# A change to a kernel

A Trainium2 kernel in Tile for eight cores. Each change is traced through the code before it is run; then its result is given, and at the end why.

## The inputs

From the reference program:

~~~python
D_MODEL = 1024
BATCH = 1
SEQ = 1024
DEPTH = 1
ML_WIDTH = D_MODEL // 2
ML_HEADS = 4
ML_HEAD_DIM = ML_WIDTH // ML_HEADS
ML_CHUNK = 128
G_WIDTH = D_MODEL // 4
G_HEADS = 4
G_HEAD_DIM = G_WIDTH // G_HEADS
G_CHUNK = 128
C_WIDTH = D_MODEL // 4
C_GROUPS = 4
CONV_WIDTH = 31
MIX_WIDTH = ML_WIDTH + G_WIDTH + C_WIDTH
P_IN = 4 * ML_WIDTH + 2 * ML_HEADS + 2 * G_WIDTH + 2 * C_WIDTH
N_EXPERTS = 16
N_GROUPS = 4
EXPERTS_PER_GROUP = N_EXPERTS // N_GROUPS
TOP_K = 2
D_EXPERT = D_MODEL // 2
DEEPNORM_ALPHA = (2.0 * DEPTH) ** 0.25
DEEPNORM_BETA = (8.0 * DEPTH) ** -0.25
LN_EPS = 1e-5
kernel_name = "hybrid_mlstm_gmlp_conv_groupmoe_deepnorm"
~~~

The reference program's inputs, by name, type and shape, before any split over the cores:

~~~text
x: bfloat16 [1, 1024, 1024]
w_in: bfloat16 [1, 1024, 3080]
b_in: bfloat16 [1, 3080]
mlstm_norm_w: bfloat16 [1, 512]
gmlp_norm_w: bfloat16 [1, 256]
gmlp_norm_b: bfloat16 [1, 256]
gmlp_ws: bfloat16 [1, 4, 128, 128]
gmlp_bs: bfloat16 [1, 4, 128]
conv_w: bfloat16 [1, 31, 256]
conv_b: bfloat16 [1, 256]
conv_norm_w: bfloat16 [1, 256]
conv_norm_b: bfloat16 [1, 256]
w_out: bfloat16 [1, 1024, 1024]
ln1_w: bfloat16 [1, 1024]
ln1_b: bfloat16 [1, 1024]
router_w: bfloat16 [1024, 16]
router_b: bfloat16 [16]
w_gate: bfloat16 [1, 16, 1024, 512]
w_up: bfloat16 [1, 16, 1024, 512]
w_down: bfloat16 [1, 16, 512, 1024]
ln2_w: bfloat16 [1, 1024]
ln2_b: bfloat16 [1, 1024]
~~~

## The kernel

This version passes the check below. Parts that the changes do not touch are left out, as marked.

~~~python
from concourse import bass, mybir
from concourse.libnrt import PhysicalAddress, get_dma_mask_from_physical, logical_to_physical_core_id
BF = mybir.dt.bfloat16
F32 = mybir.dt.float32
U32 = mybir.dt.uint32
I32 = mybir.dt.int32
ALU = mybir.AluOpType
ACTF = mybir.ActivationFunctionType
AX = mybir.AxisListType
ALPHA = 2.0 ** 0.25
GROUPS = [list(range(8))]
BIG = 1.0e30
def input_shard_spec():
    half = (None, None, None, "hbm")
    return {"w_gate": half, "w_up": half, "w_down": (None, None, "hbm", None)}
def bc(ap, shape):
    return ap.to_broadcast(shape)
def kernel(tc, ins, outs):
    build(tc, ins, outs, None)
def build(tc, ins, outs, stage):
    nc = tc.nc
    gp = nc.gpsimd
    V_, A_, T_ = nc.vector, nc.scalar, nc.tensor
# ... lines 24 to 27 left out
    SYNC = mybir.DependencyInfo(mybir.DependencyClass.Sync, mybir.DependencyReason.DATA)
    from contextlib import ExitStack
    ctx = ExitStack()
    with ctx:
        cst = ctx.enter_context(tc.sbuf_pool(name="cst", bufs=1))
        wk = ctx.enter_context(tc.sbuf_pool(name="wk", bufs=1))
# ... lines 34 to 36 left out
        def psum(shape, dt=F32, name="ps"):
            return ps.tile(shape, dt, name=name, tag="ps")
        def psum_y(shape, dt=F32):
            return py_.tile(shape, dt, name="py", tag="py")
        def gate(dmas, after):
            for d in dmas:
                tc.add_manual_dep(d.ins, after.ins.name, SYNC, reason="load order")
        gmark = cst.tile([1, 16], F32, name="gmark")
        def mark_after_last(j):
            return gp.memset(gmark[:, j:j + 1], 0.0)
        st = wk.tile([128, 8, 536], BF, name="st", tag="YA")
        gr = wk.tile([128, 8, 18], F32, name="gr")
        xall = tc.dram_tile([8, 128, 1024], BF, name="xall")
        xhalf = [xall[:, :, hf * 512:(hf + 1) * 512] for hf in range(2)]
        block = ExitStack()
        cc = block.enter_context(tc.collective(replica_groups=GROUPS, shared_outs=[st[:], gr[:]] + xhalf, sems=4))
        def gather_all(j, dst, src, **kw):
            inc = cc.remote_dma_broadcast_einops(dst, src, remote_sem=cc.sems[j], **kw)
            cc.wait_inc(cc.sems[j], inc, acquire=[dst])
        wz = cst.tile([128, 512], BF, name="wz")
        V_.memset(wz[:], 0.0)
        def warm(n, ap=None):
            ap = wz[:] if ap is None else ap
            p = psum([128, 512])
            for _ in range(n):
                T_.matmul(p[:, 0:ap.shape[-1]], lhsT=wz[:, 0:128], rhs=ap, start=True, stop=True)
        idf = cst.tile([128, 128], F32, name="idf")
        idb = cst.tile([128, 128], BF, name="idb")
# ... lines 65 to 69 left out
        xo = wk.tile([128, 1024], BF, name="xo")
        xh = wk.tile([32, 1024], BF, name="xh", tag="XH")
        brow = cst.tile([128, 3080], BF, name="brow")
        cw_r = cst.tile([31, 256], BF, name="cw_r")
        wif = wk.tile([128, 8, 8], BF, name="wif")
# ... lines 75 to 83 left out
        wk_ = wk.tile([128, 8, 512], BF, name="wk_", tag="A1")
        wv_ = wk.tile([128, 8, 512], BF, name="wv_", tag="A2")
        wqc = wk.tile([128, 2, 8, 512], BF, name="wqc", tag="B")
        wq_, wc_ = wqc[:, 0], wqc[:, 1]
        wgm = wk.tile([128, 8, 512], BF, name="wgm", tag="YB")
        w_out = wk.tile([128, 8, 1024], BF, name="w_out", tag="D")
        w_ov = ins["w_out"][0].rearrange("(k p) c -> p k c", p=128)
        def wload(t, c0, n=512):
            return nc.sync.dma_start(out=t, in_=w_in[:, :, c0:c0 + n])
        wload(wk_[:], 512)
        wload(wv_[:], 1024)
        cb_row = cst.tile([128, 256], BF, name="cb_row")
        gp.memset(cb_row[:], 0.0)
        nc.sync.dma_start(out=cb_row[0:1, :], in_=ins["conv_b"][:, :])
        bs_r = cst.tile([128, 128], BF, name="bs_r")
        gp.memset(bs_r[:], 0.0)
        nc.sync.dma_start(out=bs_r[0:4, :], in_=ins["gmlp_bs"][0])
        bq4 = cst.tile([128, 128], BF, name="bq4")
# ... lines 102 to 105 left out
        rowv = wk.tile([128, 2048], BF, name="rowv", tag="WD")
# ... lines 107 to 109 left out
        onesb = cst.tile([128, 160], BF, name="onesb")
        V_.memset(onesb[:], 0.0)
        V_.memset(onesb[0:1, :], 1.0)
        onesf = cst.tile([128, 128], F32, name="onesf")
        V_.memset(onesf[:], 1.0)
        one1 = cst.tile([1, 1], F32, name="one1")
        V_.memset(one1[:], 1.0)
        epst = cst.tile([128, 1], F32, name="epst")
        V_.memset(epst[:], 1e-5 / (ALPHA * ALPHA))
        nhalf = cst.tile([128, 4], F32, name="nhalf")
        V_.memset(nhalf[:], -0.5)
        vx = wk.tile([128, 4, 130], BF, name="vx")
        V_.memset(vx[:, :, 128:130], 1.0)
        cmk = cst.tile([128, 8, 8], F32, name="cmk")
        V_.memset(cmk[:], 1.0)
        rst = cst.tile([128, 32], F32, name="rst")
        V_.memset(rst[:], 1.0)
        V_.memset(rst[:].rearrange("p (h r) -> p h r", r=8)[:, :, 0:1], 0.0)
        itf = wk.tile([128, 2, 12], F32, name="itf")
# ... lines 129 to 131 left out
        triu = cst.tile([128, 128], F32, name="triu")
# ... lines 133 to 136 left out
        bigm = cst.tile([128, 128], F32, name="bigm")
        V_.tensor_scalar(bigm[:], triu[:], -BIG, BIG, ALU.mult, ALU.add)
        ida = cst.tile([128, 2, 128], BF, name="ida")
        V_.tensor_scalar(ida[:, 0], idf[:], 1.1875, None, ALU.mult)
        V_.tensor_scalar(ida[:, 1], idf[:], ALPHA - 1.1875, None, ALU.mult)
        maskr = cst.tile([128, 1, 8], F32, name="maskr")
        V_.tensor_copy(maskr[:], cmk[:, bass.ds(pid_v, 1), :])
        pen = cst.tile([128, 1, 8], F32, name="pen")
        V_.tensor_scalar(pen[:], maskr[:], BIG, -BIG, ALU.mult, ALU.add)
        def iota(shape, pattern, mult, base=0, dt=F32, name="io"):
            t = cst.tile(shape, dt, name=name)
            gp.iota(t[:], pattern=pattern, base=base, channel_multiplier=mult, allow_small_or_imprecise_dtypes=True)
            return t
        io128 = iota([128, 128], [[1, 128]], 0, dt=BF, name="io128")
# ... lines 151 to 155 left out
        thx = cst.tile([128, 11, 3], F32, name="thx")
        W4 = cst.tile([128, 8, 4], F32, name="W4")
        gp.iota(W4[:, :, 0:1], pattern=[[0, 8], [0, 1]], base=0, channel_multiplier=1, allow_small_or_imprecise_dtypes=True)
        gp.iota(W4[:, :, 1:2], pattern=[[128, 8], [0, 1]], base=0, channel_multiplier=0, allow_small_or_imprecise_dtypes=True)
        onesq = cst.tile([128, 128], BF, name="onesq")
        ncum = cst.tile([128, 128], BF, name="ncum")
        f16 = cst.tile([128, 16], BF, name="f16")
        foldw = cst.tile([128, 8, 128], BF, name="foldw")
        pm = {nt: cst.tile([128, 128], F32, name="pm%d" % nt) for nt in (1, 2)}
        def pool_constants():
            gp.tensor_scalar(thx[:], thr[:], 1024.0, 0.5, ALU.is_ge, ALU.mult)
            gp.tensor_tensor(thr[:], thr[:], thx[:], ALU.add)
            gp.memset(onesq[:], 1.0)
            gp.memset(ncum[:], 0.0)
            gp.affine_select(out=ncum[:], in_=ncum[:], compare_op=ALU.is_ge, fill=-1.0, base=-1,
                             pattern=[[1, 128]], channel_multiplier=-1)
        def pool_constants2():
# ... lines 173 to 176 left out
            for m in range(8):
                gp.tensor_copy(foldw[:, m, m * 16:(m + 1) * 16], f16[:])
            for nt in (1, 2):
                nq = 8 // nt
                if nt > 1:
                    gp.memset(pm[nt][:], 0.0)
                for b in range(nt):
                    q = slice(b * nq * 16, (b + 1) * nq * 16)
                    gp.tensor_scalar(pm[nt][q, q].rearrange("p (n a) -> p n a", a=16),
                                     bc(f16[q].unsqueeze(1), [nq * 16, nq, 16]), 1.0 / nq, None, ALU.mult)
        def rstd_of(var_ap, eps, n, name):
            t = wk.tile([128, n], F32, name=name)
            V_.tensor_scalar(t[:], var_ap, eps, None, ALU.add)
            gp.tensor_tensor(t[:], t[:], nhalf[:, 0:n], ALU.pow)
            return t
        cwT = cst.tile([128, 2, 31], F32, name="cwT")
# ... lines 193 to 196 left out
        diag = wk.tile([128, 2, 32, 128], BF, name="diag", tag="C")
        def diag_pool(g, j0):
            n = min(4, 31 - j0)
            gp.tensor_tensor(diag[:, g, j0:j0 + n], bc(idb[:].unsqueeze(1), [128, n, 128]),
                             bc(cwT[:, g, j0:j0 + n].unsqueeze(2), [128, n, 128]), ALU.mult)
        dj = iter(range(20))
        def diag_dve(n):
            for _ in range(n):
                j = next(dj, None)
                if j is not None:
                    V_.tensor_scalar(diag[:, 1, j], idb[:], cwT[:, 1, j:j + 1], None, ALU.mult)
# ... lines 208 to 211 left out
        xT = wk.tile([128, 8, 160], BF, name="xT")
# ... lines 213 to 227 left out
        def bias(p, b0, n):
            T_.matmul(p[:], lhsT=onesb[:, 0:128], rhs=brow[:, b0:b0 + n], start=True, stop=False)
        bias(p_if, 2048, 8)
        def proj(p, wt, c0, n, ks=range(8)):
            for k in ks:
                T_.matmul(p[:], lhsT=xT[:, k, 32:160], rhs=wt[:, k, c0:c0 + n], start=False, stop=(k == 7))
        proj(p_if, wif, 0, 8)
        def k_mm(ks):
            for k in ks:
                T_.matmul(p_k[:], lhsT=xT[:, k, 32:160], rhs=wk_[:, k, :], start=False, stop=(k == 7))
        bias(p_k, 512, 512)
        k_mm(range(0, 4))
        ifs = wk.tile([128, 8], F32, name="ifs")
        V_.tensor_copy(ifs[:], p_if[:])
        nab = wk.tile([128, 4], F32, name="nab")
        V_.scalar_tensor_tensor(nab[:], ifs[:, 4:8], -1.0, ifs[:, 4:8], ALU.mult, ALU.min)
        ex = wk.tile([128, 4], F32, name="ex")
        A_.activation(ex[:], nab[:], ACTF.Exp)
        ln = wk.tile([128, 4], F32, name="ln")
        A_.activation(ln[:], ex[:], ACTF.Ln, bias=1.0)
        diag_dve(3)
        lf = wk.tile([128, 4], F32, name="lf")
        V_.scalar_tensor_tensor(lf[:], ifs[:, 4:8], 0.0, ln[:], ALU.min, ALU.subtract)
        pb = psum([128, 8])
        T_.matmul(pb[:, 0:4], lhsT=triu[:], rhs=lf[:], start=True, stop=True)
        T_.matmul(pb[:, 4:8], lhsT=onesf[:], rhs=lf[:], start=True, stop=True)
        k_mm(range(4, 6))
        diag_dve(2)
        rcol = wk.tile([128, 4], F32, name="rcol")
        V_.tensor_sub(rcol[:], ifs[:, 0:4], pb[:, 0:4])
        pR = psum([128, 4, 128])
        for h in range(4):
            T_.matmul(pR[:, h, :], lhsT=bc(rcol[:, h:h + 1], [128, 128]), rhs=idf[:], start=True, stop=True)
        k_mm(range(6, 8))
        bg = wk.tile([128, 8], F32, name="bg")
        V_.tensor_copy(bg[:], pb[:])
        snd = wk.tile([128, 536], BF, name="snd")
# ... lines 265 to 267 left out
        ksb = wk.tile([128, 512], BF, name="ksb")
# ... lines 269 to 273 left out
        cm = wk.tile([128, 4, 128], F32, name="cm", tag="CM")
        for h in range(4):
            V_.tensor_tensor_scan(cm[:, h, :], pR[:, h, :], onesf[:], -3.0e38, ALU.max, ALU.bypass)
        wls = wk.tile([128, 4], F32, name="wls")
        V_.tensor_sub(wls[:], rcol[:], cm[:, :, 127])
        wl = wk.tile([128, 4], F32, name="wl")
        A_.activation(wl[:], wls[:], ACTF.Exp)
        V_.tensor_add(sc8[:, 0:4], bg[:, 4:8], cm[:, :, 127])
        kw = wk.tile([128, 4, 128], BF, name="kw")
# ... lines 283 to 286 left out
        kT = wk.tile([128, 4, 128], BF, name="kT")
# ... lines 288 to 290 left out
        for hf in range(2):
            pc = psum([128, 2, 130])
            for j in range(2):
                h = hf * 2 + j
                T_.matmul(pc[:, j, :], lhsT=kw[:, h], rhs=vx[:, h, :], start=True, stop=True)
            (V_.tensor_copy if hf == 0 else A_.copy)(sndv[:, hf * 2:hf * 2 + 2, :], pc[:])
        mT = wk.tile([128, 4, 128], F32, name="mT", tag="MT")
        V_.tensor_tensor(mT[:], cm[:], bc(bigm[:].unsqueeze(1), [128, 4, 128]), ALU.add)
        ET = wk.tile([128, 4, 128], F32, name="ET", tag="ET")
        def et(h):
            A_.activation(ET[:, h, :], mT[:, h, :], ACTF.Exp, bias=rcol[:, h:h + 1], scale=-1.0)
# ... lines 302 to 305 left out
        rw = cst.tile([128, 8, 16], BF, name="rw")
        wo_ = wk.tile([128, 8, 512], BF, name="wo_", tag="A1")
        late = [nc.sync.dma_start(out=rw[:], in_=ins["router_w"].rearrange("(k p) e -> p k e", p=128))]
        def vload(key, n):
            t = cst.tile([128, n], BF, name="v_" + key)
            src = ins[key][:].unsqueeze(0) if key == "router_b" else ins[key][:, :]
            late.append(nc.sync.dma_start(out=t[:], in_=bc(src, [128, n])))
            return t[:]
        cnw, cnb = vload("conv_norm_w", 256), vload("conv_norm_b", 256)
        ws_r = cst.tile([128, 4, 128], BF, name="ws_r")
        late.append(nc.sync.dma_start(out=ws_r[:], in_=ins["gmlp_ws"][0].rearrange("h t s -> t h s")))
        gp.affine_select(out=ws_r[:], in_=ws_r[:], compare_op=ALU.is_ge, fill=0.0, base=0,
                         pattern=[[0, 4], [-1, 128]], channel_multiplier=1)
        late.append(wload(wgm[:], 2056))
        gnw, gnb = vload("gmlp_norm_w", 256), vload("gmlp_norm_b", 256)
        mnw, rb_t = vload("mlstm_norm_w", 512), vload("router_b", 16)
        late.append(wload(wo_[:], 1536))
        late.append(nc.sync.dma_start(out=w_out[:, 4:8], in_=w_ov[:, 4:8]))
        late.append(nc.sync.dma_start(out=w_out[:, 0:4], in_=w_ov[:, 0:4]))
        l1w, l1b = vload("ln1_w", 1024), vload("ln1_b", 1024)
        gate(late, mark)
        V_.tensor_copy(kT[:], ptk[:])
        diag_dve(31)
        rmax = wk.tile([128, 4], F32, name="rmax")
        rscr = wk.tile([128, 128], F32, name="rscr", tag="RT0")
        for h in range(4):
            V_.scalar_tensor_tensor(rscr[:], cm[:, h, :], 1.0, idf[:], ALU.mult, ALU.mult, accum_out=rmax[:, h:h + 1])
        p_q = psum([128, 4, 128])
        T_.matmul(p_q[:], lhsT=bq4[:], rhs=bc(idb[:, 0:4].unsqueeze(2), [128, 4, 128]), start=True, stop=False)
        for h in range(4):
            for k in range(8):
                T_.matmul(p_q[:, h, :], lhsT=wq_[:, k, h * 128:(h + 1) * 128], rhs=xT[:, k, 32:160],
                          start=False, stop=(h == 3 and k == 7))
        qT = wk.tile([128, 4, 128], BF, name="qT")
# ... lines 340 to 343 left out
        hc = wk.tile([128, 1024], BF, name="hc", tag="HC")
        cT = wk.tile([128, 2, 160], BF, name="cT")
        pab = [[psum([128, 160]) for _ in range(2)] for g in range(2)]
        for g in range(2):
            for j in (1, 0):
                c0 = j * 256 + g * 128
                T_.matmul(pab[g][j][:], lhsT=brow[:, 2568 + c0:2568 + c0 + 128], rhs=onesb[:, 0:160], start=True, stop=False)
        def conv_proj(g):
            for j in (1, 0):
                c0 = j * 256 + g * 128
                for k in range(8):
                    T_.matmul(pab[g][j][:], lhsT=wc_[:, k, c0:c0 + 128], rhs=xT[:, k, :], start=False, stop=(k == 7))
            th = wk.tile([128, 160], F32, name="th%d" % g)
            A_.activation(th[:], pab[g][1][:], ACTF.Tanh, scale=0.5)
            return th
        def conv_glu(g, th):
            V_.scalar_tensor_tensor(cT[:, g, :], th[:], 1.0, pab[g][0][:], ALU.add, ALU.mult)
            V_.tensor_scalar(cT[:, g, 0:32], cT[:, g, 0:32], maskr[:, 0, 0:1], None, ALU.mult)
# ... lines 362 to 364 left out
        for h in range(4):
            T_.matmul(pS[:, h, :], lhsT=kT[:, h, :], rhs=qT[:, h, :], start=True, stop=True)
        PT = wk.tile([128, 4, 128], BF, name="PT")
        V_.tensor_tensor(PT[:], pS[:], ET[:], ALU.mult)
        th1 = conv_proj(1)
        nloc = wk.tile([128, 4, 130], F32, name="nloc")
        for hf in range(2):
            pn = psum([128, 2, 130])
            for j in range(2):
                h = hf * 2 + j
                T_.matmul(pn[:, j, :], lhsT=PT[:, h, :], rhs=vx[:, h, :], start=True, stop=True)
            A_.copy(nloc[:, hf * 2:hf * 2 + 2, :], pn[:])
        conv_glu(1, th1)
        pcv = psum([128, 256])
        pcl = psum([128, 16])
        p_g = psum([128, 512])
        T_.matmul(pcv[:], lhsT=onesb[:, 0:128], rhs=cb_row[:], start=True, stop=False)
        T_.matmul(p_g[:], lhsT=onesb[:, 0:128], rhs=brow[:, 2056:2568], start=True, stop=False)
        for k in range(16):
            T_.matmul(pcl[:, k:k + 1], lhsT=rowv[:, k * 128:(k + 1) * 128], rhs=onesb[:, 0:1], start=True, stop=True)
        for g in range(2):
            for j in range(31):
                T_.matmul(pcv[:, g * 128:(g + 1) * 128], lhsT=cT[:, g, 2 + j:130 + j], rhs=diag[:, g, j, :],
                          start=False, stop=(g == 1 and j == 30))
        l1c = cst.tile([128, 16], BF, name="l1c")
# ... lines 390 to 393 left out
        wsT = cst.tile([128, 4, 128], BF, name="wsT")
        ag = st[:, :, 520:536].bitcast(F32)
        am = wk.tile([128, 4, 8], F32, name="am")
        gm = wk.tile([128, 4, 8], F32, name="gm")
        mrb = bc(maskr[:], [128, 4, 8])
        V_.tensor_tensor(gm[:], ag[:, :, 4:8].rearrange("p r h -> p h r"), mrb, ALU.mult)
        gsc = wk.tile([128, 32], F32, name="gsc")
# ... lines 401 to 407 left out
        M = wk.tile([128, 4], F32, name="M")
# ... lines 409 to 411 left out
        wt = wk.tile([128, 4, 8], F32, name="wt")
        A_.activation(wt[:], am[:], ACTF.Exp)
        mm = wk.tile([128, 4], F32, name="mm")
        V_.tensor_tensor(mm[:], rmax[:], M[:], ALU.max)
        f12 = wk.tile([128, 3, 4], F32, name="f12")
# ... lines 417 to 419 left out
        sst = wk.tile([128, 8, 4, 130], BF, name="sst", tag="A2")
# ... lines 421 to 431 left out
        rwx = cst.tile([128, 8, 16], F32, name="rwx")
        gp.tensor_tensor(rwx[:], rw[:], bc(l1c[:, 0:8].unsqueeze(2), [128, 8, 16]), ALU.mult)
        proj(p_g, wgm, 0, 512)
        bst2 = wk.tile([128, 6], F32, name="bst2")
        V_.bn_stats(bst2[:], pcv[:])
        mv2 = wk.tile([128, 2], F32, name="mv2")
        V_.bn_aggr(mv2[:], bst2[:])
        rsc = rstd_of(mv2[:, 1:2], 1e-5, 1, "rsc")
        c1 = wk.tile([128, 256], F32, name="c1", tag="MT")
        V_.scalar_tensor_tensor(c1[:], pcv[:], mv2[:, 0:1], cnw, ALU.subtract, ALU.mult)
        V_.scalar_tensor_tensor(c1[:], c1[:], rsc[:], cnb, ALU.mult, ALU.add)
        ug = wk.tile([128, 512], F32, name="ug", tag="XH")
        c2 = wk.tile([128, 256], F32, name="c2", tag="RR")
# ... lines 445 to 448 left out
        num = wk.tile([128, 4, 130], F32, name="num")
        zb = wk.tile([128, 256], BF, name="zb")
        bst = wk.tile([128, 6], F32, name="bst")
        mv = wk.tile([128, 2], F32, name="mv")
        z1 = wk.tile([128, 256], F32, name="z1", tag="RT0")
        pns = []
        for hf in range(2):
            pn = psum([128, 2, 130])
            for j in range(2):
                h = hf * 2 + j
                for r in range(8):
                    T_.matmul(pn[:, j, :], lhsT=qT[:, h, :], rhs=sst[:, r, h, :], start=(r == 0), stop=(r == 7))
            pns.append(pn)
        def numer(hf):
            for j in range(2):
                h = hf * 2 + j
                V_.scalar_tensor_tensor(num[:, h, :], pns[hf][:, j, :], f12[:, 1, h:h + 1], nloc[:, h, :],
                                        ALU.mult, ALU.add)
# ... lines 467 to 477 left out
        pz = psum([128, 4, 64])
        T_.matmul(pz[:], lhsT=bs_r[:], rhs=bc(idb[:, 0:4].unsqueeze(2), [128, 4, 64]), start=True, stop=False)
        for h in range(4):
            T_.matmul(pz[:, h, :], lhsT=wsT[:, h, :], rhs=zb[:, h * 64:(h + 1) * 64], start=False, stop=(h == 3))
        proj(p_o, wo_, 0, 512, range(3, 6))
        hT = wk.tile([128, 8, 128], BF, name="hT", tag="HT")
        hTl = wk.tile([128, 2, 128], BF, name="hTl")
# ... lines 485 to 494 left out
        hbf = wk.tile([128, 256], F32, name="hbf", tag="ET")
        V_.tensor_tensor(hbf[:], pz[:].rearrange("p h d -> p (h d)"), ug[:, 0:256], ALU.mult)
        og = wk.tile([128, 512], F32, name="og")
        A_.copy(hc[:, 512:768], hbf[:])
        hlo = wk.tile([128, 256], BF, name="hlo")
        gp.tensor_tensor(hlo[:], hbf[:], hc[:, 512:768], ALU.subtract)
        A_.activation(og[:], p_o[:], ACTF.Tanh, scale=0.5)
        den = wk.tile([128, 4], F32, name="den")
        V_.scalar_tensor_tensor(den[:], num[:, :, 128], -1.0, num[:, :, 128], ALU.mult, ALU.max)
        bs4 = wk.tile([128, 4, 6], F32, name="bs4")
        mv4 = wk.tile([128, 4, 2], F32, name="mv4")
        rden = wk.tile([128, 4], F32, name="rden")
# ... lines 507 to 514 left out
        vs = wk.tile([128, 4], F32, name="vs")
# ... lines 516 to 518 left out
        ogm = wk.tile([128, 512], F32, name="ogm", tag="MT")
        V_.scalar_tensor_tensor(ogm[:], og[:], 1.0, mnw, ALU.add, ALU.mult)
        ha = wk.tile([128, 4, 128], F32, name="ha", tag="CM")
# ... lines 522 to 527 left out
        def outproj(parts, stop=False, ns=(0, 1)):
            for n in ns:
                c = slice(n * 512, (n + 1) * 512)
                for i, (l, k) in enumerate(parts):
                    T_.matmul(pys[n][:], lhsT=l, rhs=w_out[:, k, c], start=False, stop=(stop and i == len(parts) - 1))
# ... lines 533 to 541 left out
        cs = cst.tile([128, 2, 16], F32, name="cs")
# ... lines 543 to 553 left out
        outproj([(hTl[:, 0, :], 4), (hTl[:, 1, :], 5)], ns=(1,))
        outproj([(hT[:, k, :], k) for k in range(4)], stop=True)
        gp.tensor_tensor(rwx[:], rwx[:], bc(cs[:, 0:1], [128, 8, 16]), ALU.add)
        pool_constants()
        st1 = wk.tile([128, 2, 6], F32, name="st1")
        rsb = wk.tile([128, 1024], F32, name="rsb", tag="A1")
# ... lines 560 to 562 left out
        mv1 = wk.tile([128, 2], F32, name="mv1")
        V_.bn_aggr(mv1[:], st1[:].rearrange("p a b -> p (a b)"))
        rs1 = rstd_of(mv1[:, 1:2], 1e-5, 1, "rs1")
        x1 = wk.tile([128, 1024], F32, name="x1", tag="RT0")
        x1b = wk.tile([128, 1024], BF, name="x1b", tag="XB")
        def ln1(n, step):
            c = slice(n * 512, (n + 1) * 512)
            if step == 0:
                V_.scalar_tensor_tensor(x1[:, c], rsb[:, c], mv1[:, 0:1], l1w[:, c], ALU.subtract, ALU.mult)
            else:
                V_.scalar_tensor_tensor(x1b[:, c], x1[:, c], rs1[:], l1b[:, c], ALU.mult, ALU.add)
        def send_x1(hf):
            gather_all(1 + hf, xhalf[hf], x1b[:, hf * 512:(hf + 1) * 512], repeat="R p f -> S R p f", exact_deps=True)
            return mark_after_last(1 + 4 * hf)
        ln1(0, 0)
        nb1 = wk.tile([128, 1], F32, name="nb1")
# ... lines 579 to 582 left out
        wgu = wk.tile([128, 4, 8, 512], BF, name="wgu")
        wd = wk.tile([128, 4, 2, 1024], BF, name="wd", tag="WD")
# ... lines 585 to 587 left out
        def eload(e):
            g, w = divmod(e, 3)
            if w == 0:
                return nc.sync.dma_start(out=wgu[:, g, :, 0:256], in_=wgv[g, bass.ds(lsp, 1)].squeeze(0))
            if w == 1:
                return nc.sync.dma_start(out=wgu[:, g, :, 256:512], in_=wuv[g, bass.ds(lsp, 1)].squeeze(0))
            return nc.sync.dma_start(out=wd[:, g], in_=wdv[g, bass.ds(lsp, 1)].squeeze(0))
        for e in range(5):
            gate([eload(e)], mark)
        rT = wk.tile([128, 8, 128], F32, name="rT", tag="A2")
        for hf in range(2):
            pt = psum([128, 4, 128])
            for j in range(4):
                k = hf * 4 + j
                T_.transpose(pt[:, j, :], rsb[:, k * 128:(k + 1) * 128], idf[:])
            A_.copy(rT[:, hf * 4:hf * 4 + 4, :], pt[:])
            if hf == 0:
                warm(2)
        A_.activation(x1[:, 512:1024], rsb[:, 512:1024], ACTF.Identity, bias=nb1[:], scale=rs1[:])
        gp.tensor_tensor(x1[:, 512:1024], x1[:, 512:1024], l1w[:, 512:1024], ALU.mult)
        gp.tensor_tensor(x1b[:, 512:1024], x1[:, 512:1024], l1b[:, 512:1024], ALU.add)
        pl = psum([128, 16])
        for k in range(8):
            T_.matmul(pl[:], lhsT=rT[:, k, :], rhs=rwx[:, k], start=(k == 0), stop=(k == 7))
        sg = wk.tile([128, 16], F32, name="sg")
        V_.scalar_tensor_tensor(sg[:], pl[:], rs1[:], cs[:, 1], ALU.mult, ALU.add)
        A_.activation(sg[:], sg[:], ACTF.Sigmoid)
        sel = wk.tile([128, 4, 4], F32, name="sel")
        nc.vector.tensor_tensor(sel[:].rearrange("p a b -> p (a b)"), sg[:], rb_t, ALU.add)
        selp = sel[:].rearrange("p g (a b) -> p g a b", b=2)
        hl = wk.tile([128, 2, 4, 2], F32, name="hl")
        nc.vector.tensor_tensor(hl[:, 0], selp[:, :, :, 0], selp[:, :, :, 1], ALU.max)
        nc.vector.tensor_tensor(hl[:, 1], selp[:, :, :, 0], selp[:, :, :, 1], ALU.min)
        m4 = wk.tile([128, 4, 4], F32, name="m4")
        nc.vector.tensor_tensor(m4[:, 0], hl[:, 0, :, 0], hl[:, 0, :, 1], ALU.min)
        nc.vector.tensor_tensor(m4[:, 1], hl[:, 1, :, 0], hl[:, 1, :, 1], ALU.max)
        nc.vector.tensor_tensor(m4[:, 2], hl[:, 0, :, 0], hl[:, 0, :, 1], ALU.max)
        nc.vector.tensor_tensor(m4[:, 1], m4[:, 0], m4[:, 1], ALU.max)
        nc.vector.tensor_tensor(m4[:, 3], m4[:, 1], m4[:, 2], ALU.add)
        oh = wk.tile([128, 4, 4], F32, name="oh")
        nc.vector.tensor_tensor(oh[:], sel[:], bc(m4[:, 1].unsqueeze(2), [128, 4, 4]), ALU.is_ge)
        gmx = wk.tile([128, 1], F32, name="gmx")
        nc.vector.reduce_max(gmx[:], m4[:, 3], axis=AX.X)
        eq = wk.tile([128, 4], F32, name="eq")
        nc.vector.tensor_scalar(eq[:], m4[:, 3], gmx[:], None, ALU.is_equal)
        nc.vector.tensor_tensor(oh[:].rearrange("p a b -> p (a b)"), oh[:].rearrange("p a b -> p (a b)"), sg[:], ALU.mult)
        ceq = wk.tile([128, 4], F32, name="ceq")
        nc.vector.tensor_tensor_scan(ceq[:], eq[:], eq[:], 0.0, ALU.add, ALU.bypass)
        gtx = wk.tile([128, 18], F32, name="gtx")
        fl4 = gtx[:, 16:18].bitcast(BF)
        nc.vector.scalar_tensor_tensor(fl4, ceq[:], 1.0, eq[:], ALU.is_equal, ALU.mult)
        nc.vector.tensor_tensor(gtx[:, 0:16].rearrange("p (a b) -> p a b", b=4), oh[:],
                                bc(fl4.unsqueeze(2), [128, 4, 4]), ALU.mult)
        gather_all(3, gr[:], gtx[:], repeat="R p f -> S p R f")
        mark_x1 = send_x1(1)
        gate([eload(5)], mark_x1)
        block.close()
        A_.preload_act_table_set("silu_and_others")
        ind = gr[:, :, 16:18].bitcast(BF).rearrange("p r g -> p g r")
        pc = psum([128, 2, 4, 8])
        T_.matmul(pc[:, 1], lhsT=onesq[:], rhs=ind, start=True, stop=True)
        T_.matmul(pc[:, 0], lhsT=ncum[:], rhs=ind, start=True, stop=True)
        S = wk.tile([128, 32], F32, name="S")
        V_.tensor_tensor_scan(S[:], pc[:, 1].rearrange("p g r -> p (g r)"), rst[:], 0.0, ALU.add, ALU.bypass)
        q1 = wk.tile([128, 4, 8], F32, name="q1")
        q1f = q1[:].rearrange("p g r -> p (g r)")
        V_.tensor_tensor(q1f, S[:], pc[:, 0].rearrange("p g r -> p (g r)"), ALU.add)
        V_.tensor_tensor(q1[:], q1[:], ind, ALU.mult)
        pos = wk.tile([128, 8], I32, name="pos")
        with nc.allow_low_precision(reason="small integers"):
            V_.reduce_sum(pos[:], q1[:].rearrange("p g r -> p r g"), axis=AX.X)
        Bv = S[:].rearrange("p (g r) -> p g r", r=8)[:, 0:3, 7]
        ub = wk.tile([128, 8], I32, name="ub")
        V_.tensor_scalar(ub[:], pos[:], 127, None, ALU.bitwise_and)
        ge = wk.tile([128, 8, 9], F32, name="ge")
        V_.tensor_tensor(ge[:], bc(pos[:].unsqueeze(2), [128, 8, 9]), bc(io9[:].unsqueeze(1), [128, 8, 9]), ALU.is_ge)
        OHhi = wk.tile([128, 8, 8], F32, name="OHhi")
        gp.tensor_tensor(OHhi[:], ge[:, :, 0:8], ge[:, :, 1:9], ALU.subtract)
        V = wk.tile([128, 8, 4, 8], BF, name="V")
        gp.tensor_tensor(V[:, :, 0:2], bc(OHhi[:].unsqueeze(2), [128, 8, 2, 8]),
                         bc(W4[:, :, 0:2].unsqueeze(3), [128, 8, 2, 8]), ALU.mult)
        OHlo = wk.tile([128, 8, 128], BF, name="OHlo", tag="MT")
        for (a, b) in ((0, 4), (4, 8)):
            V_.tensor_tensor(OHlo[:, a:b], bc(io128[:].unsqueeze(1), [128, b - a, 128]),
                             bc(ub[:, a:b].unsqueeze(2), [128, b - a, 128]), ALU.is_equal)
        pinv = psum([128, 2, 8])
        for r in range(8):
            for q in range(2):
                T_.matmul(pinv[:, 0], lhsT=OHlo[:, r, :], rhs=V[:, r, q], start=(r == 0 and q == 0),
                          stop=(r == 7 and q == 1))
        warm(7)
        nb = wk.tile([128, 11, 3], F32, name="nb")
        V_.tensor_tensor(nb[:], thr[:], bc(Bv.unsqueeze(1), [128, 11, 3]), ALU.is_gt)
        idx = wk.tile([128, 8], U32, name="idx")
        V_.tensor_copy(idx[:], pinv[:, 0])
        xsh = [wk.tile([128, 4, 1024], BF, name="xs%d" % i, tag="A%d" % (i + 1)) for i in range(2)]
        xrows = xall.rearrange("r p f -> (r p) f")
        for t in range(8):
            gp.indirect_dma_start(out=xsh[t // 4][:, t % 4, :], out_offset=None, in_=xrows,
                                  in_offset=bass.IndirectOffsetOnAxis(ap=idx[:, t:t + 1], axis=0))
            if 1 <= t < 7:
                markg = gp.memset(gmark[:, t + 8:t + 9], 0.0)
                gate([eload(t + 5)], markg)
        l2p = {}
        for nt in (1, 2):
            nq, w = 8 // nt, 128 * nt
            l2p[nt] = []
            for k in ("ln2_w", "ln2_b"):
                t = cst.tile([128, w], BF, name="%s_%d" % (k, nt))
                for m in range(8):
                    n = m % nq
                    gate([nc.sync.dma_start(out=t[m * 16:(m + 1) * 16, :],
                                            in_=bc(ins[k][:, n * w:(n + 1) * w], [16, w]))], markg)
                l2p[nt].append(t)
        gl = wk.tile([128, 8], F32, name="gl")
        grl = gr[:, :, 0:16].rearrange("p r (g l) -> p r g l", l=4)
        V_.reduce_sum(gl[:], grl[:, :, :, bass.ds(lv, 1)].rearrange("p r g l -> p r (g l)"), axis=AX.X)
        gsm = wk.tile([128, 8], F32, name="gsm")
        V_.reduce_sum(gsm[:], gr[:, :, 0:16], axis=AX.X)
        til, grp = itf[:, 0, 0:11], itf[:, 1, 0:11]
        V_.reduce_sum(grp, nb[:], axis=AX.X)
        V_.tensor_scalar(gsm[:], gsm[:], ALPHA, None, ALU.mult)
        V_.tensor_sub(til, kio[:], grp)
        V_.reciprocal(gsm[:], gsm[:])
        V_.tensor_tensor(gl[:], gl[:], gsm[:], ALU.mult)
        glb = wk.tile([128, 8], BF, name="glb")
        V_.tensor_copy(glb[:], gl[:])
        V_.tensor_copy(W4[:, :, 2], glb[:])
        iti = wk.tile([1, 2, 12], I32, name="iti")
        V_.tensor_copy(iti[:], itf[0:1])
        V_.tensor_sub(W4[:, :, 3], gl[:], W4[:, :, 2])
        sg3 = wk.tile([128, 8, 3], F32, name="sg3")
        V_.tensor_tensor(sg3[:], bc(sval[:].unsqueeze(2), [128, 8, 3]), bc(Bv.unsqueeze(1), [128, 8, 3]), ALU.is_ge)
        V_.tensor_tensor(V[:, :, 2:4], bc(OHhi[:].unsqueeze(2), [128, 8, 2, 8]),
                         bc(W4[:, :, 2:4].unsqueeze(3), [128, 8, 2, 8]), ALU.mult)
        gid = wk.tile([128, 8], F32, name="gid")
        V_.reduce_sum(gid[:], sg3[:], axis=AX.X)
        k1 = wk.tile([128, 11, 8], F32, name="k1")
        k2 = wk.tile([128, 11, 8], F32, name="k2")
        V_.tensor_tensor(k1[:], bc(til.unsqueeze(2), [128, 11, 8]), bc(io8[:].unsqueeze(1), [128, 11, 8]), ALU.is_equal)
        V_.tensor_tensor(k2[:], bc(grp.unsqueeze(2), [128, 11, 8]), bc(gid[:].unsqueeze(1), [128, 11, 8]), ALU.is_equal)
        V_.tensor_tensor(k1[:], k1[:], k2[:], ALU.mult)
        xsT = wk.tile([128, 8, 8, 128], BF, name="xsT", tag="D")
        y = wk.tile([128, 8, 1024], BF, name="y", tag="B")
        def load_tile(t):
            for hf in range(2):
                pt = psum([128, 4, 128], BF)
                for j in range(4):
                    k = hf * 4 + j
                    T_.transpose(pt[:, j, :], xsh[t // 4][:, t % 4, k * 128:(k + 1) * 128], idb[:])
                (V_.tensor_copy if hf == 0 else A_.copy)(xsT[:, t, hf * 4:hf * 4 + 4, :], pt[:])
            ydst, ysrc = y[:, t, :], xsh[t // 4][:, t % 4, :]
            if t < 2:
                V_.tensor_scalar(ydst, ysrc, 0.125, None, ALU.mult)
            else:
                gp.tensor_scalar(ydst, ysrc, 0.125, None, ALU.mult)
        regs = {}
        def load_regs(i):
            regs[i] = [T_.value_load(iti[0:1, 0, i:i + 1], min_val=max(0, i - 3), max_val=min(i, 7))]
        def load_yregs(i):
            regs[i].append(V_.value_load(iti[0:1, 0, i:i + 1], min_val=max(0, i - 3), max_val=min(i, 7)))
        def gate_up(i):
            th_, gh_ = min(i, 7) + 1, min(i, 3) + 1
            if i in (0, 10):
                tr, gr_ = (0, 0) if i == 0 else (7, 3)
                ltile = xsT[:, tr]
                lw = wgu[:, gr_]
                lwd = wd[:, gr_]
            else:
                tr = regs[i][0]
                gr_ = i - tr
                ltile = xsT[:, 0:th_][:, bass.ds(tr, 1)].squeeze(1)
                lw = wgu[:, 0:gh_][:, bass.ds(gr_, 1)].squeeze(1)
                lwd = wd[:, 0:gh_][:, bass.ds(gr_, 1)].squeeze(1)
            p = psum([128, 512])
            for k in range(8):
                T_.matmul(p[:], lhsT=ltile[:, k, :], rhs=lw[:, k, :], start=(k == 0), stop=(k == 7))
            sl = wk.tile([128, 256], F32, name="sl", tag=("RR", "MT")[i % 2])
            A_.activation(sl[:], p[:, 0:256], ACTF.Silu)
            hd = wk.tile([128, 256], BF, name="hd", tag="HD%d" % (i % 2))
            V_.tensor_tensor(hd[:], sl[:], p[:, 256:512], ALU.mult)
            return hd, lwd
        def turn(i, hd, lwd):
            pt = psum([128, 2, 128], BF)
            for j in range(2):
                T_.transpose(pt[:, j, :], hd[:, j * 128:(j + 1) * 128], idb[:])
            hdT = wk.tile([128, 2, 128], BF, name="hdT", tag="HT%d" % (i % 2))
            A_.copy(hdT[:], pt[:])
            return hdT, lwd
        def down(i, hd, lwd):
            pys = []
            for n in range(2):
                py = psum_y([128, 512])
                for j in range(2):
                    T_.matmul(py[:], lhsT=hd[:, j, :], rhs=lwd[:, j, n * 512:(n + 1) * 512],
                              start=(j == 0), stop=(j == 1))
                pys.append(py)
            lo, hi = max(0, i - 3), min(i, 7)
            for n in range(2):
                c = slice(n * 512, (n + 1) * 512)
                dst = y[:, 0 if i == 0 else 7, c] if i in (0, 10) else \
                    y[:, lo:hi + 1][:, bass.ds(regs[i][1] - lo, 1), c].squeeze(1)
                V_.scalar_tensor_tensor(dst, pys[n][:], gk[:, i:i + 1], dst, ALU.mult, ALU.add)
        orr = wk.tile([128, 8, 1024], BF, name="orr", tag="C")
        pieces = ((0, 2), (2, 2), (4, 2), (6, 1), (7, 1))
        yb = [wk.tile([128, 256], BF, name="yr%d" % q) for q in range(2)]
        yb.append(wk.tile([128, 2, 1024], BF, name="yr2", tag="A1"))
        yr34 = wk.tile([128, 2, 1024], BF, name="yr34", tag="A2")
        yb += [yr34[:, 0:1], yr34[:, 1:2]]
        odst = [orr[:, t0:t0 + nt].rearrange("p b f -> p (b f)") for (t0, nt) in pieces]
        end = {}
        POOL = [mybir.EngineType.Pool]
        def to_rank0(j, q, src):
            cc = end["cc"]
            t0, nt = pieces[q]
            nq, w = 8 // nt, 128 * nt
            for arm in tc.SwitchCoreId(POOL):
                rank = arm.logical % 8
                phys = [logical_to_physical_core_id(arm.logical - rank + r, arm.node_id_4, trn_type="TRN2")
                        for r in range(8)]
                masks = [get_dma_mask_from_physical(p, phys[0]) for p in phys]
                engines = [[e for e in range(16) if m >> e & 1] for m in masks]
                share_of = [len(e) // 8 for e in engines]
                to = PhysicalAddress.from_phys(phys[0])
                sends = []
                for m in range(8):
                    b, n = divmod(m, nq)
                    mine = engines[rank][m * share_of[rank]:(m + 1) * share_of[rank]]
                    sends.append(bass.RemoteDMATransfer(
                        dma_engine_mask=sum(1 << e for e in mine),
                        srcs=[src[m * 16:(m + 1) * 16, :]],
                        dsts=[bass.Dst(orr[rank * 16:(rank + 1) * 16, t0 + b, n * w:(n + 1) * w], rid=to.rid,
                                       pnc=to.pnc, write_sem=cc.sems[j].sem)],
                        alu_op=bass.HOSTGEN_ALU_COPY))
                cc.remote_dma_fused(sends)
                if rank == 0:
                    cc.wait_inc(cc.sems[j], 8 * sum(share_of), acquire=[odst[q]])
        def pull_y(q):
            t0, nt = pieces[q]
            dst, src = yb[q][:], y[:, t0:t0 + nt].rearrange("p b f -> p (b f)")
            with tc.collective(replica_groups=GROUPS, shared_outs=[dst], shared_ins=[src], sems=1) as cc:
                (rs,) = cc.sems
                inc = cc.remote_dma_broadcast_einops(dst, src, remote_sem=rs, reduce="R (S a) (m f) -> S (m a) f",
                                                     op=ALU.add, sizes={"m": 8}, exact_deps=True)
                cc.wait_inc(rs, inc, acquire=[dst], acquire_for_writing=[src])
        def open_end():
            end["block"] = ExitStack()
            end["cc"] = end["block"].enter_context(
                tc.collective(replica_groups=GROUPS, shared_outs=[yb[2][:], yb[3], yb[4]] + odst, sems=8))
        def share(j, dst, src, **kw):
            cc = end["cc"]
            inc = cc.remote_dma_broadcast_einops(dst, src, remote_sem=cc.sems[j], exact_deps=True, **kw)
            cc.wait_inc(cc.sems[j], inc, acquire=[dst])
        def push_y(q):
            t0, nt = pieces[q]
            share(q + 3, yb[q][:] if q == 2 else yb[q], y[:, t0:t0 + nt], rearrange="R (S a) b c -> S (R a) b c")
        lnp = {}
        def fold(q, ms=range(8)):
            t0, nt = pieces[q]
            nq, w = 8 // nt, 128 * nt
            if ms[0] == 0:
                lnp[q] = psum([128, w])
            py = lnp[q]
            for m in ms:
                b, n = divmod(m, nq)
                T_.matmul(py[:], lhsT=foldw[:, m, :], rhs=yb[q][:, b, n * w:(n + 1) * w],
                          start=(m == 0), stop=(m == 7))
        def stats(q):
            mvz = wk.tile([128, 2], F32, name="mvz%d" % q)
            if q >= 2:
                py, w = lnp[q], 128 * pieces[q][1]
                junk = wk.tile([128, 256], F32, name="junk", tag="RR")
                A_.activation(junk[:, 0:w], py[:], ACTF.Identity, scale=1.0 / w, accum_out=mvz[:, 0:1])
                A_.activation(junk[:, 0:w], py[:], ACTF.Square, scale=w ** -0.5, accum_out=mvz[:, 1:2])
                lnp[q] = py, mvz
                return
            py = yb[q]
            st2 = wk.tile([128, 6], F32, name="st2%d" % q)
            V_.bn_stats(st2[:], py[:])
            V_.bn_aggr(mvz[:], st2[:])
            V_.scalar_tensor_tensor(mvz[:, 1:2], mvz[:, 0:1], mvz[:, 0:1], mvz[:, 1:2], ALU.mult, ALU.add)
            lnp[q] = py, mvz
        def combine(q):
            py, mvz = lnp[q]
            pq = psum([128, 2])
            T_.matmul(pq[:], lhsT=pm[pieces[q][1]][:], rhs=mvz[:], start=True, stop=True)
            lnp[q] = py, pq
        def finish_a(q):
            t0, nt = pieces[q]
            w = 128 * nt
            py, pq = lnp[q]
            rs2 = wk.tile([128, 1], F32, name="rs2%d" % q)
            V_.tensor_scalar(rs2[:], pq[:, 0:1], pq[:, 0:1], pq[:, 1:2], ALU.mult, ALU.subtract)
            if q < 1:
                V_.tensor_scalar(rs2[:], rs2[:], -1.0, 1e-5 / (ALPHA * ALPHA), ALU.mult, ALU.add)
                gp.tensor_tensor(rs2[:], rs2[:], nhalf[:, 0:1], ALU.pow)
            elif q > 1:
                root(rs2)
            r2 = wk.tile([128, w], F32, name="r2%d" % q, tag=("RT0", "ET")[q % 2])
            V_.scalar_tensor_tensor(r2[:], py[:], pq[:, 0:1], l2p[nt][0][:], ALU.subtract, ALU.mult)
            lnp[q] = rs2, r2
        def root(rs2):
            A_.activation(rs2[:], rs2[:], ACTF.Sqrt, scale=-1.0, bias=epst[:])
        def finish_b(q):
            t0, nt = pieces[q]
            rs2, r2 = lnp[q]
            if q == 1:
                root(rs2)
            ob = wk.tile([128, 128 * nt], BF, name="ob%d" % q, tag=("XB", "HC", "XB", "HC", "HT0")[q])
            if q >= 1:
                V_.reciprocal(rs2[:], rs2[:])
            V_.scalar_tensor_tensor(ob[:], r2[:], rs2[:], l2p[nt][1][:], ALU.mult, ALU.add)
            to_rank0(q, q, ob[:])
        sc = {}
        def scatter(*tiles):
            for arm in tc.SwitchCoreId(POOL):
                if arm.logical % 8:
                    continue
                for t in tiles:
                    d = gp.indirect_dma_start(out=out[0], in_=orr[:, t, :], in_offset=None,
                                              out_offset=bass.IndirectOffsetOnAxis(ap=idx[:, t:t + 1], axis=0))
                    for o in sc.setdefault(int(arm), []):
                        tc.declare_no_dep(d.ins, o.ins, reason="rows are distinct")
                    sc[int(arm)].append(d)
        load_regs(1)
        load_regs(2)
        load_tile(0)
        prev = None
        for i in range(11):
            cur = gate_up(i)
            if i == 0:
                load_tile(1)
                pgs = psum([128, 8])
                for r in range(8):
                    for q in range(2):
                        T_.matmul(pgs[:], lhsT=OHlo[:, r, :], rhs=V[:, r, 2 + q], start=(r == 0 and q == 0),
                                  stop=(r == 7 and q == 1))
                gs = wk.tile([128, 8], F32, name="gs")
                V_.tensor_copy(gs[:], pgs[:])
                V_.tensor_tensor(k1[:], k1[:], bc(gs[:].unsqueeze(1), [128, 11, 8]), ALU.mult)
                gk = wk.tile([128, 11], F32, name="gk")
                V_.reduce_sum(gk[:], k1[:], axis=AX.X)
            if 1 <= i < 7:
                load_tile(i + 1)
            if 1 <= i < 8:
                load_regs(i + 2)
            if 1 <= i < 10:
                load_yregs(i)
            if prev is not None:
                down(i - 1, *prev)
            if i == 8:
                combine(0)
            if i in (5, 7):
                pull_y((i - 5) // 2)
            if i == 5:
                pool_constants2()
            if i == 7:
                open_end()
            if i == 8:
                finish_a(0)
            if i == 9:
                push_y(2)
                finish_b(0)
                stats(1)
            if i == 10:
                push_y(3)
                scatter(0, 1)
                combine(1)
                finish_a(1)
            prev = turn(i, *cur)
            if i == 7:
                stats(0)
        A_.preload_act_table_set("sqrt_and_others")
        fold(2, range(0, 4))
        down(10, *prev)
        push_y(4)
        finish_b(1)
        fold(2, range(4, 8))
        stats(2)
        fold(3)
        stats(3)
        combine(2)
        finish_a(2)
        finish_b(2)
        scatter(2)
        combine(3)
        fold(4)
        stats(4)
        finish_a(3)
        finish_b(3)
        scatter(3)
        combine(4)
        finish_a(4)
        finish_b(4)
        scatter(4, 5)
        scatter(6)
        scatter(7)
        end["block"].close()
def store_debug(nc, out, t):
    nc.sync.dma_start(out=out[0, 0:128, :], in_=t[:])
~~~

## The check

Each version is built for the chip and then run in the instruction-level simulator with its race detector on. The run must end, and the outputs must be finite and agree with the reference within bounds. A version can fail by a data race, a semaphore race, a deadlock, NaN or inf, wrong values, a read of memory that it has not written, or a refusal by the build. The simulator fills memory that was never written with NaN and refuses most reads of bytes that still belong to an earlier tile. Tile gives a tile its slot at its first write; tiles of one tag take their slots in the order in which the code first writes them, while other ready work may be reordered; a deadlock over slots is found when the kernel is built.

## Change 1, to the kernel above

~~~diff
--- before.py
+++ after.py
@@ -797,6 +797,7 @@
         odst = [orr[:, t0:t0 + nt].rearrange("p b f -> p (b f)") for (t0, nt) in pieces]
         end = {}
         POOL = [mybir.EngineType.Pool]
+        sent = {}
         def to_rank0(j, q, src):
             cc = end["cc"]
             t0, nt = pieces[q]
@@ -819,7 +820,8 @@
                         dsts=[bass.Dst(orr[rank * 16:(rank + 1) * 16, t0 + b, n * w:(n + 1) * w], rid=to.rid,
                                        pnc=to.pnc, write_sem=cc.sems[j].sem)],
                         alu_op=bass.HOSTGEN_ALU_COPY))
-                cc.remote_dma_fused(sends)
+                cc.remote_dma_fused(sends, local_sem=cc.sems[8])
+                sent.setdefault(int(arm), []).append((8 * share_of[rank], src))
                 if rank == 0:
                     cc.wait_inc(cc.sems[j], 8 * sum(share_of), acquire=[odst[q]])
         def pull_y(q):
@@ -833,7 +835,7 @@
         def open_end():
             end["block"] = ExitStack()
             end["cc"] = end["block"].enter_context(
-                tc.collective(replica_groups=GROUPS, shared_outs=[yb[2][:], yb[3], yb[4]] + odst, sems=8))
+                tc.collective(replica_groups=GROUPS, shared_outs=[yb[2][:], yb[3], yb[4]] + odst, sems=9))
         def share(j, dst, src, **kw):
             cc = end["cc"]
             inc = cc.remote_dma_broadcast_einops(dst, src, remote_sem=cc.sems[j], exact_deps=True, **kw)
@@ -982,6 +984,9 @@
         scatter(4, 5)
         scatter(6)
         scatter(7)
+        for arm in tc.SwitchCoreId(POOL):
+            end["cc"].wait_inc(end["cc"].sems[8], sum(n for n, _ in sent[int(arm)]), block_collective=True,
+                               acquire_for_writing=[a for _, a in sent[int(arm)]])
         end["block"].close()
 def store_debug(nc, out, t):
     nc.sync.dma_start(out=out[0, 0:128, :], in_=t[:])
~~~

### Trace

1. The diff, hunk by hunk.
 - Hunk 1 adds an empty dict `sent`, at build time only.
 - Hunk 2 adds `local_sem=cc.sems[8]` to `remote_dma_fused` and records `(8 * share_of[rank], src)` for each arm. The sources are `ob[:]` tiles of `wk`, tags XB, HC, XB, HC, HT0.
 - Hunk 3 raises `sems=8` to `sems=9`.
 - Hunk 4 adds, per arm on Pool after `scatter(7)`, one `wait_inc` on `sems[8]` for the whole sum, with `acquire_for_writing` over all recorded sources.
 - No PSUM bank, shape or tile size changes.

2. Semaphore indices. `to_rank0(q, q, ob[:])` uses `sems[0..4]`. `push_y(q)` uses `sems[q + 3]`, which is 5, 6, 7 for q = 2, 3, 4. Index 8 is new, and `sems=9` makes it legal. It is shared with no remote arrival. This closes by the index list. Whether nine semaphores exceed a builder limit is not shown, and the chip has 256 per core.

3. Count. Does the sum match what is posted? Each call makes 8 sends, each with a mask of `share_of[rank]` engines. Rank 0's existing wait, `8 * sum(share_of)`, counts one increment per engine per send: 8 sends times the share for each rank. By the same rule one call posts `8 * share_of[rank]` locally. With a 16-engine mask the share is 2, so a call gives 16 and five calls give 80. The appended values are 16, 16, 16, 16, 16, sum 80. Waiting only for the full total also avoids reading meaning into an intermediate count, which the Trainium skill's "DMA: Bandwidth & Descriptors" warns about when several DMAs share a semaphore. No earlier wait on `sems[8]` exists, so a semaphore race closes here.

4. Keys. `sent.setdefault(int(arm), [])` is filled in `tc.SwitchCoreId(POOL)` and read under the same switch, as `sc` is. Every arm appends on every call, five times, before the last loop reads it. No missing key arises, provided the arms number alike at each switch, on which `sc[int(arm)]` already rests.

5. Lifetimes of the sources. The line is `ob = wk.tile([128, 128 * nt], BF, name="ob%d" % q, tag=("XB", "HC", "XB", "HC", "HT0")[q % ...])` in effect, and `wk` has `bufs=1`.
 - q=0: ob0 in XB, after x1b.
 - q=1: ob1 in HC, after hc.
 - q=2: ob2 in XB, after ob0.
 - q=3: ob3 in HC, after ob1.
 - q=4: ob4 in HT0, after the `hdT` tiles of even i.
 Correction: the tag is indexed by `[q]` directly; the assignment above is unchanged.

6. Who holds ob0? Before the change its accessors were the `V_.scalar_tensor_tensor(ob[:], ...)` write and the arms' `remote_dma_fused(sends)`. Its release could follow the q=0 send, in time for ob2. After the change a further access names it: `acquire_for_writing=[a for _, a in sent[int(arm)]]` contains ob0's AP, recorded as `src`. A tile's release depends on all its accessors, so ob0 keeps the only XB slot until that last `wait_inc`.

7. Can the last `wait_inc` run before ob2 is written? It asks for 80, and the send of ob2 supplies 16 of these. The same call also names ob2, and it stands after all five sends on the Pool side. The send of ob2 reads what `finish_b(2)` writes. That write is ob2's first, so it needs the XB slot. The cycle is:
 - ob2's first write waits for ob0's release;
 - ob0's release waits for the final `wait_inc`;
 - the final `wait_inc` waits for ob2's send;
 - ob2's send waits for ob2's write.
 Nothing breaks it. Reordering cannot, since the final `wait_inc` also names ob2, whose first write needs the slot that ob0 holds.

8. HC trip by hand. ob1 is sent in `finish_b(1)` and named in the last wait. ob3 is first written in `finish_b(3)`, before that wait, in the same slot. This is a second cycle of the same form. ob4 in HT0 has no later tile, so it closes alone.

9. Could it instead be a race? If the final wait did not count as an access, ob2's write might overrun ob0's outstanding reads, because completion now goes to `sems[8]` and nothing waits on it before `finish_b(2)`. The acquire does take the AP of the tile, though, and the slot rule binds first, when the kernel is built. `pull_y` acquires its source right after its own send, with no reuse between, so it meets no such cycle.

10. Remaining places. The wait precedes `end["block"].close()`, inside the collective. `orr` and its `wait_inc` on rank 0 are unchanged. `pool_constants2` is partly left out and touches none of this.

11. Weighing. Counts, indices and keys agree. The tile lifetimes do not: one deferred acquire over all five sources keeps ob0 and ob1 alive past the first writes of ob2 and ob3 in single-slot tags. That is met on every schedule, at build time. A race over the source buffers is the lesser possibility. The forecast is a slot deadlock.

Verdict before the run: it deadlocks (chance of passing: 8 in 100).

### Result

The version deadlocked.

~~~text
concourse.bass_interp.DeadlockException: Deadlock detected!
Tile ob2_3339 (needed by I-3341, InstTensorScalarPtr from kernel.py::901) is waiting for a slot of tag 'XB' of pool 'wk' (bufs=1); all of that tag's slots are held by ob0_1706.
If the tiles on a line above must be live at the same time, raise bufs= for their tag or give some of them another tag.
Core 0, ins I-3342, BassTileSwitchBlock from kernel.py::805 deadlocked waiting for instruction I-3341, InstTensorScalarPtr from kernel.py::901 to complete in instruction I-3342
Core 0, ins I-3919, BassTileSwitchBlock from kernel.py::905 deadlocked waiting for instruction I-3342, BassTileSwitchBlock from kernel.py::805 to start in instruction I-3919
Core 0, ins I-4128, InstTensorScalarPtr from kernel.py::882 deadlocked waiting for instruction I-3341, InstTensorScalarPtr from kernel.py::901 to start in instruction I-4128
Core 0, ins I-4129, InstActivation from kernel.py::892 deadlocked waiting for instruction I-4128, InstTensorScalarPtr from kernel.py::882 to complete in instruction I-4129
Core 0, ins I-4131, InstTensorScalarPtr from kernel.py::889 deadlocked waiting for instruction I-4128, InstTensorScalarPtr from kernel.py::882 to start in instruction I-4131
Core 0, ins I-4133, InstReciprocal from kernel.py::900 deadlocked waiting for instruction I-4129, InstActivation from kernel.py::892 to complete in instruction I-4133
Core 0, ins I-4133, InstReciprocal from kernel.py::900 deadlocked waiting for instruction I-4131, InstTensorScalarPtr from kernel.py::889 to start in instruction I-4133
Core 0, ins I-4134, InstTensorScalarPtr from kernel.py::901 deadlocked waiting for instruction I-4133, InstReciprocal from kernel.py::900 to complete in instruction I-4134
Core 0, ins I-4134, InstTensorScalarPtr from kernel.py::901 deadlocked waiting for instruction I-4131, InstTensorScalarPtr from kernel.py::889 to complete in instruction I-4134
Core 0, ins I-4135, BassTileSwitchBlock from
~~~

## Trying a fix

Steps 7 and 8 found it. In the message, I-3341 at line 901 is ob2's first write and ob0_1706 holds XB; switch I-3342 (line 805) waits for I-3341. The printed text is cut. ob3 behind ob1 in HC needs the same cure.

~~~diff
--- before.py
+++ after.py
@@ -896,5 +896,5 @@
             if q == 1:
                 root(rs2)
-            ob = wk.tile([128, 128 * nt], BF, name="ob%d" % q, tag=("XB", "HC", "XB", "HC", "HT0")[q])
+            ob = wk.tile([128, 128 * nt], BF, name="ob%d" % q, tag=("XB", "HC", "HD1", "HT1", "HT0")[q])
             if q >= 1:
                 V_.reciprocal(rs2[:], rs2[:])
~~~

The five sources now have five slots, so all stay live until the single wait for 80. HD1 and HT1 last hold hd and hdT of i=9, consumed before ob2 and ob3 are needed; both slots have 512 bytes per partition, enough for ob2's 512 and ob3's 256. Space is unchanged. The main remaining risk is the local count, which the deadlock may have hidden: the trace infers 16 per call from the arrival rule. Chance of passing: 77 in 100.

The patched version passed the check.

The run confirms that separate slots for `ob2` and `ob3` remove the deadlock and that the local count is met; the patched version was not run on a chip. The HC half was not tested alone. "the single wait for 80" is too definite: the code sums `8 * share_of[rank]`, which gives 80 only for a share of 2. The patch cures the fault and gives up only the reuse of XB and HC among the sends. No other place needs mending.

## Why change 1 failed

The deciding rule is that Tile releases a tile only after all its accessors. Here `block_collective=True` makes the last call a real wait on Pool, and `acquire_for_writing` makes it a late accessor of all five sources. Before the change no late access named them, so an `ob` tile could give its slot to the next one of its tag. The last wait also names `ob2` and stands after its send on the Pool side, and both need `ob2` written first in the slot that `ob0` holds. The printed part of the message shows `ob0` in XB's only slot but does not name the last wait; that link is read from the diff, and the patched run bears it out. The patch is a cure: the late wait stays and five sources can be live together.

On a chip. The build stops while the instructions are being ordered, so no program exists and nothing reaches a chip.

The trace in hindsight. The deciding steps are 6, 7 and 8, which hold; the patched version removes both circles.

Step 5 is false where it quotes `[q % ...]`; the code reads `[q]`, which its own correction says, and the assignment of tags is unaffected. Step 3's "16" per call and "80" rest on an assumed 16-engine mask, which no printed line gives; the circle does not depend on it.

The patched version keeps `sems=9`, the sum and the `sent` keys, so the doubts in steps 2, 3 and 4 are settled for this check. Step 9's doubt is settled too: the acquire counted as an access.

To carry over. When a change adds or defers an access or wait that names earlier tiles, list every tile it names. Then check that they do not hold all the slots of a tag while a later tile of that tag must be written before that access can run or that wait can be met.
